# A change to a kernel

A Trainium2 kernel in raw Bass. Each change is traced through the code before it is run; then its result is given, and at the end why.

## The inputs

From the reference program:

~~~python
D_MODEL = 1024
BATCH = 1
SEQ = 512
DEPTH = 1
CTX_LEN = 256
GRID_W = 64
N_HEADS = 16
N_KV_HEADS = 4
GROUP = N_HEADS // N_KV_HEADS
HEAD_DIM = D_MODEL // N_HEADS
ATTN_WIDTH = N_HEADS * HEAD_DIM
KV_WIDTH = N_KV_HEADS * HEAD_DIM
WINDOW = 128
Q_BLOCK = 128
ROPE_BASE = 10000.0
CONV_WIDTH = D_MODEL
CONV_SIZE = 3
N_EXPERTS = 16
EXPERT_FF = D_MODEL
CAPACITY_FACTOR = 2
N_MOD = 6
IN_WIDTH = ATTN_WIDTH + 2 * KV_WIDTH + 3 * CONV_WIDTH + 2 * D_MODEL
EPS = 1e-6
NEG_INF = -1e30
GMLP_WIDTH = 768
GMLP_GROUPS = 4
GMLP_GROUP_DIM = GMLP_WIDTH // GMLP_GROUPS
GMLP_CHUNK = 128
HEAD_DIM_2 = 64
HEADS_PER_GROUP = 4
DILATED_GROUPS = ((128, 1), (512, 4), (2048, 16))
N_ATTN_GROUPS = 3
N_ATTN_HEADS = N_ATTN_GROUPS * HEADS_PER_GROUP
ATTN_WIDTH_2 = N_ATTN_HEADS * HEAD_DIM_2
ATTN_OUT_WIDTH = HEADS_PER_GROUP * HEAD_DIM_2
ATTN_BLOCK = 128
ROPE_THETA = 500000.0
ROT_DIM = HEAD_DIM_2 // 4
N_BRANCHES = 2
D_FF = 2816
CONV_WIDTH_2 = 3
_drawn_inputs = setup_inputs
def setup_inputs(seed=0):
    out = dict(first_inputs(seed))
    for name, value in second_inputs(seed + 1).items():
        if name != "x":
            out[name + "_2"] = value
    return out
def setup_inputs(seed=0):
    import zlib
    import numpy as np
    out = dict(_drawn_inputs(seed))
    spreads = {}
    factors = {'ctx': 3.696,
     'norm1_g': 5.212,
     'attn_sink': 8.0,
     'norm2_g': 6.415,
     'mix_norm_g_2': 4.801,
     'gmlp_norm_g_2': 8.0,
     'ffn_norm_g_2': 11.121,
     'conv_b_2': 31.946,
     'final_norm_g_2': 8.07}
    for name, (base, spread) in spreads.items():
        noise = np.random.default_rng([zlib.crc32(name.encode()), seed]).standard_normal(out[name].shape)
        drawn = base * np.exp(spread * noise) if base else spread * noise
        out[name] = jnp.asarray(drawn.astype(out[name].dtype))
    for name, factor in factors.items():
        out[name] = (out[name] * factor).astype(out[name].dtype)
    return out
~~~

## The kernel

This version passes the check below. Parts that the changes do not touch are left out, as marked.

~~~python
from contextlib import ExitStack
import numpy as np
import concourse.bass as bass
from concourse import mybir
P = 128
T = 512
D = 1024
L = 256
NE = 16
CAP = 64
FF = 2816
F32 = mybir.dt.float32
# ... lines 13 to 17 left out
AX = mybir.AxisListType
TWO_PI_INV = 0.15915494309189535
MAGIC = 12582912.0
C_COS, C_SIN, C_IOTA, C_FREQ, C_SIGN, C_ID = 0, 512, 1024, 1088, 1089, 1090
# ... lines 22 to 26 left out
def two_pi_parts():
    parts, rest = [], 2.0 * np.pi
# ... lines 29 to 34 left out
class Queues:
# ... lines 36 to 44 left out
    def wait(self, e, tokens):
        for t in tokens:
# ... lines 47 to 55 left out
            self.items[e].append(lambda sem=sem, value=value, e=e: self.eng[e].wait_ge(sem, value))
    def op(self, e, fn, *tokens, inc=True):
        self.wait(e, tokens)
        if inc:
            self.count[e] += 1
            sem = self.sem[e]
            self.items[e].append(lambda: fn(self.eng[e]).then_inc(sem, 1))
            return (e, sem, self.count[e])
        self.items[e].append(lambda: fn(self.eng[e]))
        return None
    def new_sem(self, name):
        return [name, self.ctx.enter_context(self.nc.semaphore(name)), 0]
    def dma(self, e, out, in_, s, *tokens):
        self.wait(e, tokens)
        s[2] += 16
        value, sem = s[2], s[1]
        self.items[e].append(lambda: self.eng[e].dma_start(out, in_).then_inc(sem, 16))
        return (s[0], sem, value)
    def load(self, out, in_, token):
        self.items["sp"].append(lambda: self.eng["sp"].dma_start(out, in_).then_inc(token[1], 16))
# ... lines 76 to 78 left out
def build(nc, a, out):
    with ExitStack() as top:
        q = Queues(nc, top)
        sc = ExitStack()
        def sb(name, cols, dt=F32, stack=top, parts=P):
            return stack.enter_context(nc.sbuf_tensor(name, [parts, cols], dt))
        ps = top.enter_context(nc.psum_tensor("ps", [P, 8 * 512], F32))
        def bank(b, lo=0, hi=512):
            return ps[:, b * 512 + lo:b * 512 + hi]
        free = {b: None for b in range(8)}
        def mm(o, l, r, start, stop, *tokens, inc=False):
            return q.op("pe", lambda e: e.matmul(o, l, r, start=start, stop=stop, skip_group_check=True),
                        *tokens, inc=inc)
        def tr(o, i, ident, *tokens, inc=False):
            return q.op("pe", lambda e: e.transpose(o, i, ident), *tokens, inc=inc)
        def act(o, i, f, *tokens, bias=None, scale=None, accum=None):
            kw = {}
            if bias is not None:
                kw["bias"] = bias
            if scale is not None:
                kw["scale"] = scale
            if accum is not None:
                kw["accum_out"] = accum
            return q.op("act", lambda e: e.activation(o, i, f, **kw), *tokens)
        def tt(o, x, y, op, *tokens, e="dve"):
            return q.op(e, lambda g: g.tensor_tensor(o, x, y, op), *tokens)
        def ts(o, x, s1, s2, op0, op1, *tokens, e="dve"):
            return q.op(e, lambda g: g.tensor_scalar(o, x, s1, s2, op0, op1), *tokens)
        def ts1(o, x, s1, op0, *tokens, e="dve"):
            return q.op(e, lambda g: g.tensor_scalar(o, x, s1, None, op0), *tokens)
        def stt(o, x, s, y, op0, op1, *tokens):
            return q.op("dve", lambda g: g.scalar_tensor_tensor(o, x, s, y, op0, op1), *tokens)
# ... lines 111 to 162 left out
        soon = []
# ... lines 164 to 170 left out
        lb = {"banks": [0, 1], "n": 0}
# ... lines 172 to 181 left out
        def lin_t(*args):
            for _ in lin_steps(*args):
                pass
        def lin_wide(s, hh, hl, N, evac, *tokens):
            ahead(s)
            nm = s.cols // P
# ... lines 188 to 202 left out
        def lin_steps(parts, hh, hl, N, evac, *tokens):
            nm = parts[0].cols // P
            tot = sum(s.nk for s in parts)
            bs = [None] * nm
            if len(parts) > 1:
                bs = [next_bank() for _ in range(nm)]
            base = 0
            for n, s in enumerate(parts):
                ahead(s)
                hi, lo, tok, i = s.split
                for m in range(nm):
                    if bs[m] is None:
                        bs[m] = next_bank()
                    o = bank(bs[m], 0, N)
                    for k in range(s.nk):
                        first, last = base + k == 0, base + k == tot - 1
                        c = slice(m * P, (m + 1) * P)
                        w = (free[bs[m]], tok) if k == 0 else ()
                        g = [t[base + k] if isinstance(t, dict) else t for t in tokens]
                        mm(o, hi[:, k, c], hh[:, base + k, 0:N], first, False, *w, *g)
                        mm(o, hi[:, k, c], hl[:, base + k, 0:N], False, False)
                        t = mm(o, lo[:, k, c], hh[:, base + k, 0:N], False, last,
                               inc=last or (k == s.nk - 1 and m == nm - 1))
                    if m == nm - 1:
                        wfree[i] = t
                    flush()
                    if last:
                        free[bs[m]] = evac(m, o, t)
                    yield
                base += s.nk
        def lin_units(s, hh, hl, N, evac, *tokens):
            prepare(s)
            hi, lo, tok, i = s.split
            for m in range(s.cols // P):
                b = next_bank()
                o = bank(b, 0, N)
                c = slice(m * P, (m + 1) * P)
                for k in range(s.nk):
                    g = [t[k] if isinstance(t, dict) else t for t in tokens]
                    mm(o, hi[:, k, c], hh[:, k, 0:N], k == 0, False, free[b], tok, *g)
                    mm(o, hi[:, k, c], hl[:, k, 0:N], False, False)
                    t = mm(o, lo[:, k, c], hh[:, k, 0:N], False, k == s.nk - 1, inc=k == s.nk - 1)
                    if k == s.nk - 1:
                        wfree[i] = t
                        free[b] = evac(m, o, t)
                        flush()
                    if k % 2:
                        advance()
                        if m == 0 and k == 1:
                            n = plan.index(s) + 1
                            if n < len(plan) and slabs.index(plan[n]) <= slabs.index(s) + 3:
                                soon.append(plan[n].steps)
                        yield
# ... lines 256 to 271 left out
        acc2 = sb("acc2", 512)
# ... lines 273 to 286 left out
        small = sb("small", 192)
        tb = sb("tb", 1540)
        state["tb"] = None
        X = sb("X", 4096)
        x_d = nc.dram_tensor("x_spill", (P, 4096), F32, kind="Internal").ap()
        s_sp = q.new_sem("s_sp")
# ... lines 293 to 302 left out
        ident = cst[:, C_ID:C_ID + 128]
        sc1 = ExitStack()
        wsp[:] = [[sb(f"wsp{i}{h}", 2048, F32R, sc1) for h in "hl"] for i in range(2)]
        H = sb("H", 8192, F32R, sc1)
# ... lines 307 to 311 left out
        tbr = sb("tbr", 512, F32R, sc1)
        mk = sb("mk", M_END1, BF16, sc1)
        Hh = H[:, 0:4096].rearrange("p (c t) -> p c t", t=T)
        Hl = H[:, 4096:8192].rearrange("p (c t) -> p c t", t=T)
# ... lines 316 to 345 left out
        free[0] = t_vt1
# ... lines 347 to 353 left out
        def mod_slab(s, n):
# ... lines 355 to 360 left out
            for h in range(2):
                t2 = tr(bank(b, 256 + 2 * h, 258 + 2 * h), mrow[:, h * P:(h + 1) * P], ident[0:2, 0:2], t,
                        inc=h == 1)
# ... lines 364 to 428 left out
        def apply(norm, src, gA, evac, *tokens, dst=None):
            N = norm.N
# ... lines 431 to 438 left out
        def split_to(hh, hl, done, gB=None, after=None):
            def f(c, o, t):
                N = o.shape[-1]
# ... lines 442 to 450 left out
        def sp_slab(w, k0, nk, c0, ncols=256):
# ... lines 452 to 502 left out
        free[5] = t_vt2
# ... lines 504 to 515 left out
        Q = KR[:, 6144:8192].rearrange("p (i t) -> p i t", t=T)
        Vx = V[:, 0:1024].rearrange("p (a n) -> p a n", n=256)
        Vc = V[:, 1024:1536].rearrange("p (a n) -> p a n", n=256)
        def twice(src, hi, lo, m, N, t):
            tr_ = tbr[:, 0:N]
            t0 = act(tr_, src, ACT.Copy, t, state.get("tbr"))
# ... lines 522 to 542 left out
        t_h = {}
        nx.tok = {0: state["tb"], 1: state["tb"]}
        apply(nx, Xv, gA1, split_to(Hh, Hl, t_h, sh1, after=t_ctx_done), t_gA)
# ... lines 546 to 549 left out
        def rope(o, t, cos, sin, mask, after):
# ... lines 551 to 553 left out
            t3 = tt(w, w, sin, ALU.mult, t1, t_cst, e="pool")
            t4 = tt(u, u, w, ALU.add, t2, t3, e="pool")
            return u, t4, t2
        t_kx = []
        def ev_k(m, o, t):
            u, t4, t2 = rope(o, t, cosT, sinT, half_turn, state.get("tb2"))
# ... lines 560 to 576 left out
        def scores(g, b, jj, t_q):
            lo_, hi_ = max(0, b - 1) * P, min(4, b + 2) * P
            W = hi_ - lo_
# ... lines 580 to 583 left out
            t_pn, S_ = [], {}
            for i in range(2):
                idx = 2 * jj + i
                h = 4 * g + idx
                if i:
                    w0, c0 = 4 * 512, 3 * 512 + 256
                else:
                    w0, c0 = 3 * 512 - W, 3 * 512
                S0, S1 = ps[:, w0:w0 + W], ps[:, c0:c0 + 256]
                qa = Q[:, idx, b * P:(b + 1) * P]
# ... lines 594 to 603 left out
            for i in range(2):
                h, S = S_[i]
                mx = sm[:, base + i:base + i + 1]
                t = q.op("dve", lambda e, mx=mx, S=S: e.reduce_max(mx, S, axis=AX.X), t, p_free[pn])
            for i in range(2):
                h, S = S_[i]
                mx, nm = sm[:, base + i:base + i + 1], sm[:, 16 + base + i:17 + base + i]
                su, es = sm[:, 32 + base + i:33 + base + i], sm[:, 48 + base + i:49 + base + i]
# ... lines 612 to 617 left out
        def normalise(job):
            g, b, jj, pn, lo_, nch, t_pn = job
            base, W, pb = 8 * pn, nch * P, pbuf[pn]
            for i in range(2):
                su, es = sm[:, 32 + base + i:33 + base + i], sm[:, 48 + base + i:49 + base + i]
# ... lines 623 to 625 left out
        def turn_p(job):
            g, b, jj, pn, lo_, nch, t_pn = job
# ... lines 628 to 630 left out
            for c0 in range(0, nt, 2):
                bk = 6 + (c0 // 2) % 2
                for c in range(c0, min(nt, c0 + 2)):
                    for i in range(2):
                        p0 = c * P if i == 0 else (c + 2) % nt * P
                        t = tr(bank(bk, (c - c0) * 256 + i * P, (c - c0) * 256 + (i + 1) * P),
                               pb[:, i, p0:p0 + P], ident, t_pn, free[bk],
                               inc=c == min(nt, c0 + 2) - 1 and i == 1)
# ... lines 639 to 645 left out
        def values(job):
            g, b, jj, pn, lo_, nch, t_pn, t_ev = job
            ob = bank(5, 0, P)
# ... lines 649 to 693 left out
        def q_units(g, m):
            def ev_q(_, o, t):
                u, t4, t2 = rope(o, t, cosT, sinT, half_turn, state.get("tb2"))
                def parts():
                    yield
                    t0 = act(tbr[:, :], u, ACT.Copy, t4, state.get("tbr"), scale=0.125)
                    for par in range(2):
                        r = slice(64 * par, 64 * par + 64)
                        i = 2 * m + par
                        t1 = act(Q[0:64, i, :], u[r, :], ACT.Copy, t4, state.get(("scores", m)), scale=0.125)
                    yield
                    for par in range(2):
                        r = slice(64 * par, 64 * par + 64)
                        i = 2 * m + par
                        t3 = stt(Q[64:128, i, :], u[r, :], 0.125, tbr[r, :].bitcast(F32), ALU.mult, ALU.subtract,
                                 t0, state.get(("scores", m)))
                    state["tbr"] = t3
                    state["tb2"] = [t1, t3]
                    t_q[g, m] = [t1, t3]
# ... lines 713 to 729 left out
        for _ in q_units(0, 0):
# ... lines 731 to 733 left out
        fill = fills()
        scored = turned = None
        for g in range(4):
            for n in range(8):
                new = scores(g, n % 4, n // 4, t_q[g, n // 4])
# ... lines 739 to 744 left out
                turned = turn_p(scored) if scored else None
# ... lines 746 to 748 left out
                scored = new
                next(fill, None)
        for _ in fill:
# ... lines 752 to 765 left out
        for c in range(8):
            t1 = act(yh[:, c, :], yf[:, c, :], ACT.Copy, t_y[c], state["scores"])
            t_ys[c] = tt(yl[:, c, :], yf[:, c, :], yh[:, c, :].bitcast(F32), ALU.subtract, t1, state["scores"])
        t_reload = q.dma("act", X[:, :], x_d, s_sp, t_ys[7], t_spill)
        t_conv = t_att
        lb["banks"] = [0, 1, 2, 3, 4, 5, 6]
        sg = tb[:, 0:1024].rearrange("p (m t) -> p m t", t=T)
        Mv = M[:, :].rearrange("p (c t) -> p c t", t=T)
        def gate_pair(sl, hh, hl, toks, put, Hh=Hh, Hl=Hl, hook=None):
            for n in range(len(sl)):
# ... lines 776 to 782 left out
                lin_t([sl[n][0]], Hh, Hl, T, ev_g)
                if hook and n == len(sl) - 1:
                    hook()
                lin_t([sl[n][1]], hh, hl, T, ev_p, toks)
# ... lines 787 to 793 left out
        t_gA2 = stt(gA2[:, :], modv[:, 32:40, 0], 1.0, n2g, ALU.add, ALU.mult, t_mod)
        g1c, sh2, g2c = modv[:, 16:24, 0], modv[:, 24:32, 0], modv[:, 40:48, 0]
        t_o = {}
        for c in range(8):
            t1 = act(yh[:, c, :], oT[:, c, :], ACT.Copy, t_gc, t_oT[c])
            t_o[c] = tt(yl[:, c, :], oT[:, c, :], yh[:, c, :].bitcast(F32), ALU.subtract, t1, t_gc)
        t_mh = {}
        def split_m(c):
            t1 = act(Hh[:, c, :], Mv[:, c, :], ACT.Copy, state["h_done"], t_m[c])
            t_mh[c] = tt(Hl[:, c, :], Mv[:, c, :], Hh[:, c, :].bitcast(F32), ALU.subtract, t1)
        posi = A[:, 2048:2560].bitcast(I32)
        s_pos = q.new_sem("s_pos")
        t_pos = q.dma("act", posi, a["positions_2"].to_broadcast([P, T]), s_pos, t_o[7])
        cos2, sin2 = cst[:, C_COS:C_COS + 512], cst[:, C_SIN:C_SIN + 512]
        ang, tn, nh, nl = (A[:, 512 * i:512 * i + 512] for i in range(4))
        def trig():
            t = cp(ang, posi, t_pos, t_o[7])
            t = ts1(ang, ang, cst[:, C_FREQ:C_FREQ + 1], ALU.mult, t, t_cst)
            yield
            t = ts1(tn, ang, TWO_PI_INV, ALU.mult, t)
            yield
            t = ts1(tn, tn, MAGIC, ALU.add, t)
            yield
            t = ts1(tn, tn, MAGIC, ALU.subtract, t)
            yield
            t = ts(nh, tn, 1.0 / 2048, MAGIC, ALU.mult, ALU.add, t)
            yield
            t = ts(nh, nh, MAGIC, 2048.0, ALU.subtract, ALU.mult, t)
            yield
            t = tt(nl, tn, nh, ALU.subtract, t)
            yield
            for cpart in two_pi_parts():
                for nn in (nh, nl):
                    t = stt(ang, nn, -cpart, ang, ALU.mult, ALU.add, t)
                    yield
            t = ts(ang, ang, float(np.float32(3.1415925)), float(np.float32(-3.1415925)), ALU.min, ALU.max, t)
            yield
# ... lines 831 to 834 left out
            t_sn = ts1(sin2, sin2, cst[:, C_SIGN:C_SIGN + 1], ALU.mult, t_cs)
# ... lines 836 to 838 left out
        def put_second(c, o, s, t, tg):
            t = tt(s, o, s, ALU.mult, t, tg)
            for _ in range(4):
                next(trig_steps, None)
# ... lines 843 to 852 left out
        for _ in trig_steps:
            pass
# ... lines 855 to 868 left out
        rx.append((sb("rx6", 2048, F32, sc2), q.new_sem("slotx6")))
# ... lines 870 to 875 left out
        aft_v = [t_att, state["tb2"], state["tbr"], state["scores"]]
# ... lines 877 to 888 left out
        for pr in range(8):
# ... lines 890 to 892 left out
            for k in range(4):
                for e in (2 * pr, 2 * pr + 1):
                    s_exp.setdefault((e, "d"), []).append(xslab(wd[e], 2 * k))
        s_wr = q.new_sem("s_wr")
        t_wr = q.dma("act", wr[:, :].rearrange("p (k e) -> p k e", e=16),
# ... lines 898 to 901 left out
        for k in range(8):
            t = mm(ps[0:16, 5 * 512:5 * 512 + 1], wrv[:, k, :], sh2[:, k:k + 1], k == 0, k == 7, t_wr, t_mod,
                   free[5], inc=k == 7)
        lbias = small[0:16, 96:97]
        t_lb = free[5] = cp(lbias, ps[0:16, 5 * 512:5 * 512 + 1], t)
# ... lines 907 to 909 left out
        lb["banks"] = [0, 1, 2, 3]
        rt = {}
        def turn_x(c):
            b = 4 + c % 2
            for i in range(4):
                t = tr(bank(b, i * P, (i + 1) * P), Xv[:, c, i * P:(i + 1) * P], ident, t_X[c], free[b], inc=i == 3)
            v = bank(b).rearrange("p (i d) -> p i d", d=P)
            hi, lo = (h[:, :, c * P:(c + 1) * P] for h in htv)
            t0 = act(hi, v, ACT.Copy, t, t_ga)
            rt["ht"] = free[b] = tt(lo, v, hi.bitcast(F32), ALU.subtract, t0, t_ga)
            rt["lg"] = mm(ps[0:16, 6 * 512:7 * 512], wrgv[:, c, :], Xv[:, c, :], c == 0, c == 7, t_wrg,
                          free[6], inc=c == 7)
        for n in range(4):
            def ev_o(m, o, t):
                c = 2 * n + m
                t_X[c] = stt(Xv[:, c, :], o, g1c[:, c:c + 1], Xv[:, c, :], ALU.mult, ALU.add, t, t_reload)
                n2.add(c, Xv[:, c, :], t_X[c])
                late.append(lambda: turn_x(c))
                return t_X[c]
            lin_t([s_wo[n]], Hh, Hl, T, ev_o, t_mh)
        t_p1 = wfree[s_wo[3].split[3]]
        last_p1.append(t_p1)
# ... lines 932 to 937 left out
        t = tt(lgT, ps[0:16, 6 * 512:7 * 512], rs[0:16, :], ALU.mult, rt["lg"], n2.done, last_p1)
        free[6] = t
        t = ts1(lgT, lgT, lbias, ALU.add, t, t_lb)
        b = 4
        for i in range(4):
            t = tr(bank(b, i * 16, i * 16 + 16), lgT[:, i * P:(i + 1) * P], ident[0:16, 0:16], t, free[b], inc=i == 3)
        af3 = af[:, 0:64].rearrange("p (i e) -> p i e", e=16)
        lg = bank(b, 0, 64).rearrange("p (i e) -> p i e", e=16)
        mx4, sm4 = small[:, 64:68], small[:, 68:72]
        t = q.op("dve", lambda e: e.reduce_max(mx4, lg, axis=AX.X), t)
        t = tt(af3, lg, mx4.unsqueeze(2).to_broadcast([P, 4, 16]), ALU.subtract, t, aft_v)
        free[b] = t
        t = act(af[:, 0:64], af[:, 0:64], ACT.Exp, t)
        t = q.op("dve", lambda e: e.reduce_sum(sm4, af3, axis=AX.X), t)
        t = q.op("dve", lambda e: e.reciprocal(sm4, sm4), t)
        t_af = tt(af3, af3, sm4.unsqueeze(2).to_broadcast([P, 4, 16]), ALU.mult, t)
        for i in range(4):
            t = tr(ps[0:16, 6 * 512 + i * P:6 * 512 + (i + 1) * P], af[:, i * 16:(i + 1) * 16], ident, t_af, free[6],
                   inc=i == 3)
        for i in range(4):
            t2 = tr(bank(5, i * P, (i + 1) * P), rs[:, i * P:(i + 1) * P], ident, n2.done, free[5], inc=i == 3)
        t3 = act(rth[:, :], bank(5), ACT.Copy, t2, last_p1)
        wk = [XE[0:16, 2048:2560], XE[0:16, 2560:3072]]
        sel, slo = XE[0:16, 3072:3584], XE[0:16, 3584:4096]
        m8 = small[0:16, 72:80]
        t = cp(wk[0], ps[0:16, 6 * 512:7 * 512], t, last_p1)
        free[6] = t
# ... lines 965 to 968 left out
        t = ts1(sel, wk[0], 0.0, ALU.is_lt, t)
# ... lines 970 to 972 left out
        t_rt = free[5] = tt(rtl[:, :], bank(5), rth[:, :].bitcast(F32), ALU.subtract, t3, aft_v)
        for i in range(4):
            t = tr(bank(6, i * 16, (i + 1) * 16), slo[:, i * P:(i + 1) * P], ident[0:16, 0:16], t_slo, free[6],
                   inc=i == 3)
        t_slt = cp(slt[:, :], bank(6, 0, 64), t, aft_v)
        free[6] = t_slt
# ... lines 979 to 987 left out
        def gather(part4):
# ... lines 989 to 993 left out
            for i in range(4):
                for part in (rth, rtl):
                    t = mm(bank(b, 0, 256), part[:, i * P:(i + 1) * P], Gq[:, i, :], i == 0 and part is rth,
                           i == 3 and part is rtl, t_rt, tg, free[b], inc=i == 3 and part is rtl)
            t_r = free[b] = act(Rs, bank(b, 0, 256), ACT.Copy, t, t_R[0])
            for c in range(8):
                b = next_bank()
                for i in range(4):
                    for part in range(2):
                        t = mm(bank(b, 0, 256), htv[part][:, i, c * P:(c + 1) * P], Gq[:, i, :],
                               i == 0 and part == 0, i == 3 and part == 1, t_ht, tg, free[b],
                               inc=i == 3 and part == 1)
                o = XEb[n][:, c, :]
                free[b] = stt(o, bank(b, 0, 256), gA2[:, c:c + 1], Rs, ALU.mult, ALU.mult, t, t_r,
                              t_e.get(4 * part4 - 5), t_slt)
                t_xe[part4, c] = act(o, o, ACT.Identity, free[b], bias=sh2[:, c:c + 1])
            t_R[0] = [free[b]]
            t_Gf[part4] = t
        lb["banks"] = [0, 1, 2, 3]
# ... lines 1013 to 1015 left out
        def gate_rows(pr):
            g4 = gr[:, :].rearrange("p (i e j) -> p i e j", e=2, j=64)
            t0 = onehot(g4, 2 * pr, 2, gr_st["free"])
            t0 = tt(g4, g4, af3[:, :, 2 * pr:2 * pr + 2].unsqueeze(3).to_broadcast([P, 4, 2, 64]), ALU.mult, t0)
            def pe():
                for i in range(4):
                    t = tr(bank(7, i * P, (i + 1) * P), gr[:, i * P:(i + 1) * P], ident, t0, free[7], inc=i == 3)
# ... lines 1023 to 1034 left out
        def expert(e):
            n = e % 2
            res = {}
            for which, b in (("g", n), ("u", 2 + n)):
                for k in range(8):
                    s = s_exp[e, which][k // 2]
                    for h in range(2):
                        t = mm(bank(b)[64 * h:64 * h + 64, :], XEb[e // 4 % 2][:, k, e % 4 * 64:(e % 4 + 1) * 64],
                               s.raw[:, k % 2, h * 512:(h + 1) * 512], k == 0, k == 7,
                               s.token, free[b], t_xe[e // 4, k], inc=k % 2 == 1 and h == 1)
                    s.released = t
                res[which] = t
            t_e[e] = t
            t1 = act(sil[n], bank(n), ACT.Silu, res["g"], sil_free[n])
            free[n] = t1
            t2 = tt(hsv[n], bank(2 + n), sil[n], ALU.mult, t1, res["u"], hs_free[n])
# ... lines 1051 to 1053 left out
        def turn(e, t2):
            n = e % 2
            for c in range(4):
                t = tr(bank(4, c * P, (c + 1) * P), hsv[n][:, c * P:(c + 1) * P], ident, t2, free[4], inc=c == 3)
# ... lines 1058 to 1061 left out
        def down(pr, toks):
            for k in range(8):
                for dh in range(2):
                    for n in range(2):
                        s = s_exp[2 * pr + n, "d"][k // 2]
                        t = mm(bank(5 + dh)[64 * n:64 * n + 64, :], hTv[n][:, k % 4, k // 4, :],
                               s.raw[:, k % 2, dh * 512:(dh + 1) * 512], k == 0, k == 7,
                               s.token, toks[n], free[5 + dh],
                               inc=(k % 2 == 1 and dh == 1) or k == 7)
# ... lines 1071 to 1075 left out
            t2 = act(Yv[n][:, 512:1024], bank(6), ACT.Copy, t, Y_free[n])
# ... lines 1077 to 1079 left out
        def combine(pr, bs=(7,), hook=None):
            for c in range(8):
                b = bs[c % len(bs)]
                t = mm(bank(b), Yv[pr % 2][:, c * P:(c + 1) * P], GT[:, (pr % 2) * 512:(pr % 2) * 512 + 512], True, True,
                       t_Y[pr], gated[pr], free[b],
                       inc=True)
                free[b] = t_X2[c] = stt(Xv[:, c, :], bank(b), g2c[:, c:c + 1], Xv[:, c, :], ALU.mult, ALU.add, t)
# ... lines 1087 to 1090 left out
        for pr in range(8):
# ... lines 1092 to 1096 left out
            if pr in (1, 2, 4):
                lb["banks"] = [1, 3, 5, 6]
# ... lines 1099 to 1120 left out
        free[0] = t
# ... lines 1122 to 1128 left out
        H = sb("H2", 8192, F32R, sc3)
        Hh = H[:, 0:4096].rearrange("p (c t) -> p c t", t=T)
        Hl = H[:, 4096:8192].rearrange("p (c t) -> p c t", t=T)
# ... lines 1132 to 1134 left out
        def sp3(w, k0, nk, c0, ncols=256):
            s = slab(rows(w, k0, nk, c0, ncols), nk, ncols, pool=slots)
            plan.append(s)
# ... lines 1138 to 1142 left out
        s_qk2, s_g1 = [], []
        for jj in range(2):
            s_qk2.append([[sp3(w_in2, 0, 8, o + 256 * g + 128 * jj, 128) for o in (1536, 2304)] for g in range(3)])
            s_g1 += [sp3(w_in2, 0, 8, 4864 + 256 * n) for n in (2 * jj, 2 * jj + 1)]
# ... lines 1147 to 1150 left out
        for half in range(2):
            o0 = 1408 * half
            ups = []
            for n in range(6):
                w = 256 if n < 5 else 128
                ups.append((sp3(wup, 0, 8, o0 + 256 * n, w), sp3(wup, 0, 8, FF + o0 + 256 * n, w)))
            s_up.append(ups)
            s_dn.append([(sp3(wdn, 11 * half, 6, 256 * n), sp3(wdn, 11 * half + 6, 5, 256 * n)) for n in range(4)])
        lb["banks"] = [0, 1, 2, 3, 4, 5, 6, 7]
        gg = gA1
        t_gg = tt(gg[:, :], fng, mixg, ALU.mult, t_rs2)
        t_h = {}
# ... lines 1163 to 1165 left out
        apply(nf, Xv, gg, split_to(Hh, Hl, t_h, after=p2), t_gg)
        t_N = {}
        for c in range(8):
            t_N[c] = stt(Xv[:, c, :], Xv[:, c, :], fng[:, c:c + 1], rs1, ALU.mult, ALU.mult, state["apply"], t_Xr[c])
        state["tb"].append(t_N[7])
        scm = ExitStack()
        M2 = sb("M2", 4096, F32, scm)
        Mv = M2[:, :].rearrange("p (c t) -> p c t", t=T)
# ... lines 1174 to 1186 left out
        t_gl = q.dma("act", gb[:, :], a["gmlp_norm_g_2"].to_broadcast([P, 768]), s_g, p2)
        t_gl = q.dma("act", ws[:, :].rearrange("p (g s) -> p g s", s=P), a["w_spatial_2"][0].rearrange("g t s -> t g s"), s_g)
        t_gl = q.dma("act", bs[:, :], a["b_spatial_2"].rearrange("o g t -> o (g t)").to_broadcast([P, 512]), s_g)
        t_ws = []
        for g in range(4):
            t_ws.append(q.op("pool", lambda e, g=g: e.affine_select(
                out=ws[:, g * P:(g + 1) * P], in_=ws[:, g * P:(g + 1) * P], compare_op=ALU.is_ge, fill=0.0,
# ... lines 1194 to 1197 left out
        for n in range(3):
# ... lines 1199 to 1202 left out
            if n:
                lin_t([s_u[n]], Hh, Hl, T, ev_gu, t_h)
            else:
                lin_wide(s_u[n], Hh, Hl, T, ev_gu, t_h)
        b = next_bank()
        for g in range(4):
            t = tr(bank(b, g * P, (g + 1) * P), ws[:, g * P:(g + 1) * P], ident, t_ws[g], free[b], inc=g == 3)
        t_wsT = cp(wsT[:, :], bank(b), t, p2)
        free[b] = t_wsT
        t_v = {}
        for n in range(3):
            def ev_gv(i, o, t):
                t_v[i] = act(vgv[:, i, 256 * n:256 * n + 256], o, ACT.Gelu, t, p2)
                return t_v[i]
            lin_n(s_va[n], Hh, Hl, [slice(i * P, (i + 1) * P) for i in range(4)], ev_gv, t_h)
        rv = small[:, 80:84]
        t_vn = {}
        for i in range(4):
            t = act(tb[:, 0:768], vgv[:, i, :], ACT.Square, t_v[i], state["tb"], accum=rv[:, i:i + 1])
            t = ts(rv[:, i:i + 1], rv[:, i:i + 1], 1.0 / 768, 1e-6, ALU.mult, ALU.add, t)
            t = act(rv[:, i:i + 1], rv[:, i:i + 1], ACT.Sqrt, t)
            t = q.op("dve", lambda e, i=i: e.reciprocal(rv[:, i:i + 1], rv[:, i:i + 1]), t)
            t_vn[i] = stt(vgv[:, i, :], vgv[:, i, :], rv[:, i:i + 1], gb[:, :], ALU.mult, ALU.mult, t, t_gl)
        t_ya = {}
        tbf = {}
        for c in range(6):
            b = next_bank()
            pieces = {0: [(0, 128, 0)], 1: [(0, 64, 0), (64, 64, 1)], 2: [(0, 128, 1)]}[c % 3]
            for i in range(4):
                for p0, np_, dg in pieces:
                    g = 2 * (c // 3) + dg
                    o = ps[p0:p0 + np_, b * 512 + i * P:b * 512 + (i + 1) * P]
                    t = mm(o, vgv[:, i, c * P + p0:c * P + p0 + np_], wsT[:, g * P:(g + 1) * P], True, True,
                           free[b], t_vn[i], t_wsT, inc=i == 3)
            o = tb[:, (c % 2) * 512:(c % 2) * 512 + 512]
            tm = []
            for p0, np_, dg in pieces:
                g = 2 * (c // 3) + dg
                r = slice(p0, p0 + np_)
                tm.append(tt(o[r, :].rearrange("p (i t) -> p i t", t=P), bank(b)[r, :].rearrange("p (i t) -> p i t", t=P),
                             bs[r, g * P:(g + 1) * P].unsqueeze(1).to_broadcast([np_, 4, P]), ALU.add, t, t_gl,
                             t_vn[3], tbf.get(c % 2)))
            free[b] = tm
            t0 = tbf[c % 2] = tt(ugv[:, c, :], ugv[:, c, :], o, ALU.mult, tm, t_u[c])
            t1 = act(yahv[:, c, :], ugv[:, c, :], ACT.Copy, t0, p2)
            t_ya[c] = tt(yalv[:, c, :], ugv[:, c, :], yahv[:, c, :].bitcast(F32), ALU.subtract, t1, p2)
        state["tb"] = [t_vn[3], tbf[0], tbf[1]]
        scg.close()
        prev.clear()
        t_m = {}
        def put_a(c, o, s, t, tg):
            t_m[c] = tt(Mv[:, c, :], o, s, ALU.mult, t, tg, p2)
            return t_m[c], t_m[c]
        gate_pair(s_g0, yahv, yalv, t_ya, put_a, Hh=Hh, Hl=Hl)
        state["tb"] = [prev[("sg", 0)], prev[("sg", 1)]]
        t_gm = [wfree[s_g0[3][1].split[3]], state["tb"]]
        scy.close()
        m2_d = nc.dram_tensor("m2_spill", (P, 4096), F32, kind="Internal").ap()
        t_xs = q.dma("act", x_d, X[:, :], s_sp, [t_N[c] for c in range(8)], t_reload)
        t_ms = q.dma("act", m2_d, M2[:, :], s_sp, [t_m[c] for c in range(8)])
        scm.close()
        t_gm = [t_gm, t_ms]
        scm = ExitStack()
        ybh = sb("ybh", 1024, F32R, scm)
        ybl = sb("ybl", 1024, F32R, scm)
        sca = ExitStack()
        q2 = sb("q2", 3072, F32R, sca)
        k2h = sb("k2h", 3072, F32R, sca)
        k2l = sb("k2l", 3072, F32R, sca)
        va = sb("va", 1024, F32, sca)
# ... lines 1273 to 1280 stand in the diff
        t_idb2 = cp(idb2[:, :], ident, t_gm)
        turn8 = list(range(8, 16)) + list(range(8)) + list(range(16, 32))
        q2v = q2[:, :].rearrange("p (g i t) -> p g i t", g=3, i=2)
        k2hv = k2h[:, :].rearrange("p (g i t) -> p g i t", g=3, i=2)
        k2lv = k2l[:, :].rearrange("p (g i t) -> p g i t", g=3, i=2)
        ropes = {"tb": state["tb"], "tbr": None, "scores": None}
        def rope2(o, t):
            w, u = tb[:, 0:512], tb[:, 512:1024]
            t1 = q.op("dve", lambda e: e.stream_shuffle(w, o, turn8), t, ropes["tb"], t_gm)
            t2 = tt(u, o, cos2, ALU.mult, t, ropes["tb"], t_cs)
            t3 = tt(w, w, sin2, ALU.mult, t1, t_sn, e="pool")
            t4 = tt(u, u, w, ALU.add, t2, t3, e="pool")
            return u, t4, t2
        vav = va[:, :].rearrange("p (i n) -> p i n", n=256)
        vrv = vr[:, :].rearrange("p (r g n) -> p r g n", r=4, g=2)
        t_v2 = []
        lin_n(s_v2[0], Hh, Hl, [slice(i * P, (i + 1) * P) for i in range(4)],
              lambda i, o, t: t_v2.append(act(vav[:, i, :], o, ACT.Copy, t, t_gm)) or t_v2[-1], t_h)
        for g in range(2):
# ... lines 1300 to 1395 stand in the diff
                def ev(m, o, t):
# ... lines 1397 to 1437 stand in the diff
        ml = MH[:, 4096:8192].rearrange("p (c t) -> p c t", t=T)
        t_mh = {}
        t_h_done = wfree[:]
        def put_b(c, o, t):
            s_ = sg1[:, c, :]
            t0 = tt(s_, o, s_, ALU.mult, t, t_sg1[c])
            t = tt(s_, Mv[:, c, :], s_, ALU.add, t0, t_mr)
            t1 = act(mh[:, c, :], s_, ACT.Copy, t, p3)
            t_mh[c] = tt(ml[:, c, :], s_, mh[:, c, :].bitcast(F32), ALU.subtract, t1, p3, e="pool")
            return t0
        lin_t([s_bb], ybhv, yblv, T, put_b, t_y2)
        t_reload = q.dma("act", X[:, :], x_d, s_sp, t_mh[7], t_xs)
        t_ga = t_h_done
        t_X3 = {}
        lb["banks"] = [0, 1, 2, 3, 4, 5, 6]
        n3 = Norm(7, tb[:, 1024:1536])
        for n in range(4):
            def ev_o2(m, o, t):
                c = 2 * n + m
                t_X3[c] = tt(Xv[:, c, :], o, Xv[:, c, :], ALU.add, t, t_reload)
                n3.add(c, Xv[:, c, :], t_X3[c])
                return t_X3[c]
            if n:
                lin_t([s_wo2[n]], mh, ml, T, ev_o2, t_mh)
            else:
                lin_wide(s_wo2[n], mh, ml, T, ev_o2, t_mh)
        t_wo2 = wfree[s_wo2[3].split[3]]
        t_h3 = {}
        n3.root(tb[:, 1024:1536])
        apply(n3, Xv, ffng, split_to(Hh, Hl, t_h3, after=t_ga), t_X3[7])
        scm.close()
        scf = ExitStack()
        hfh = sb("hfh", 5632, F32R, scf)
        hfl = sb("hfl", 5632, F32R, scf)
        hfhv = hfh[:, :].rearrange("p (c t) -> p c t", t=T)
        hflv = hfl[:, :].rearrange("p (c t) -> p c t", t=T)
        as_ = sb("as_", 2 * 514, F32, scf)
        av = as_[:, :].rearrange("p (m t) -> p m t", t=514)
        ac = sb("ac", 1024, F32, scf)
        acv = ac[:, :].rearrange("p (m t) -> p m t", t=T)
        t_a0 = q.op("pool", lambda e: e.memset(av[:, :, 0:2], 0.0), t_wo2)
        prev.clear()
        hf_free = t_wo2
        for half in range(2):
            t_hf = {}
            for n in range(6):
                def ev_a(m, o, t):
                    c = 11 * half + 2 * n + m
                    z = av[:, m, :]
                    t0 = act(z[:, 2:514], o, ACT.Copy, t, t_a0, prev.get(("cv", m)), t_wo2)
                    y = acv[:, m, :]
                    t = ts1(y, z[:, 0:512], cw2[:, c:c + 1], ALU.mult, t0, prev.get(("g", m)), t_wo2)
                    t = stt(y, z[:, 1:513], cw2[:, 22 + c:23 + c], y, ALU.mult, ALU.add, t)
                    t = stt(y, z[:, 2:514], cw2[:, 44 + c:45 + c], y, ALU.mult, ALU.add, t)
                    prev[("cv", m)] = t
                    prev[("a", m)] = act(y, y, ACT.Gelu, t, bias=cb2[:, c:c + 1])
                    return t0
                def ev_v(m, o, t):
                    c = 2 * n + m
                    y = acv[:, m, :]
                    t0 = tt(y, y, o, ALU.mult, t, prev[("a", m)])
                    t1 = act(hfhv[:, c, :], y, ACT.Copy, t0, hf_free)
                    t2 = tt(hflv[:, c, :], y, hfhv[:, c, :].bitcast(F32), ALU.subtract, t1, hf_free)
                    prev[("g", m)] = t2
                    t_hf[c] = t2
                    return t0
                (lin_t if n or half else lambda p, *r: lin_wide(p[0], *r))([s_up[half][n][0]], Hh, Hl, T, ev_a, t_h3)
                lin_t([s_up[half][n][1]], Hh, Hl, T, ev_v)
            n4 = Norm(7, tb[:, 1024:1536])
            for n in range(4):
                def ev_d(m, o, t):
                    c = 2 * n + m
                    t_X3[c] = tt(Xv[:, c, :], o, Xv[:, c, :], ALU.add, t, state["apply"])
                    if half:
                        n4.add(c, Xv[:, c, :], t_X3[c])
                    return t_X3[c]
                lin_t(list(s_dn[half][n]), hfhv, hflv, T, ev_d, t_hf)
            hf_free = wfree[s_dn[half][3][1].split[3]]
# ... lines 1516 to 1525 left out
        for c0 in (0, 4):
            for i in range(4):
                b = next_bank()
                for c in range(c0, c0 + 4):
                    t = tr(bank(b, (c - c0) * P, (c - c0 + 1) * P), Xv[:, c, i * P:(i + 1) * P], ident, t_F[c],
                           free[b], inc=c == c0 + 3)
                o = ov[:, i, c0 * P:c0 * P + 512]
                t = cp(o, bank(b), t, hf_free) if i % 2 else act(o, bank(b), ACT.Copy, t, hf_free)
                free[b] = t
                tk_out.append((i, c0, t))
        sc3.close()
        for s in slabs:
            toks = [s.after] if s.after else []
            if s.prev is not None:
                toks.append(s.prev.released)
                assert s.prev.released is not None
            q.wait("sp", [t for t in toks if t is not None])
            dst = s.slot[0][:, 0:s.nk * s.cols].rearrange("p (k n) -> p k n", n=s.cols)
            q.load(dst, s.src, s.token)
        for i, c0, te in tk_out:
            c = slice(c0 * P, c0 * P + 512)
            t = q.dma("sp", out[0, i * P:(i + 1) * P, c], ov[:, i, c], s_out, te)
# ... lines 1548 to 1550 left out
        def _(e):
            q.emit("sp")
        @block.scalar
        def _(e):
            q.emit("act")
        @block.vector
        def _(e):
            q.emit("dve")
        @block.gpsimd
        def _(e):
            q.emit("pool")
        @block.tensor
        def _(e):
# ... lines 1564 to 1596 left out
def kernel(**inputs):
    import concourse.bacc as _bacc
    from concourse.bass_utils import run_bass_kernel_spmd as _run
# ... lines 1600 to 1609 left out
~~~

## The check

Each version is built for the chip and then run in the instruction-level simulator with its race detector on. The run must end, and the outputs must be finite and agree with the reference within bounds. A version can fail by a data race, a semaphore race, a deadlock, NaN or inf, wrong values, a read of memory that it has not written, or a refusal by the build. The simulator fills memory that was never written with NaN and refuses most reads of bytes that still belong to an earlier tile.

## Change 1, to the kernel above

~~~diff
--- before.py
+++ after.py
@@ -1273,8 +1273,8 @@
         vr = sb("vr", 2048, F32, sca)
         mk2 = sb("mk2", M_END2, BF16, sca)
         idb2 = sb("idb2", 128, BF16, sca)
-        tbr2 = sb("tbr2", 512, F32R, sca)
-        pp = sb("pp", 1536, F32, sca)
+        tbr2 = acc2[:, :].bitcast(F32R)
+        pp = [sb(f"pp{i}", 1536, F32, sca) for i in range(2)]
         pT2 = sb("pT2", 1536, F32, sca)
         s_mask2 = q.new_sem("s_mask2")
         t_mask2 = q.dma("pool", mk2[:, :], a["const_c"], s_mask2, t_gm)
@@ -1300,96 +1300,112 @@
             lin_n(s_v2[1 + g], Hh, Hl, [slice(r, T, 4) for r in range(4)],
                   lambda r, o, t, g=g: t_v2.append(act(vrv[:, r, g, :], o, ACT.Copy, t, t_gm)) or t_v2[-1], t_h)
         pT2v = pT2[:, :].rearrange("p (c i n) -> p c i n", c=6, i=2)
-        ppv = pp[:, :].rearrange("p (i n) -> p i n", n=768)
+        ppv = [p_[:, :].rearrange("p (i n) -> p i n", n=768) for p_ in pp]
         ybhv = ybh[:, :].rearrange("p (c t) -> p c t", t=T)
         yblv = ybl[:, :].rearrange("p (c t) -> p c t", t=T)
         t_yb = {}
-        used2 = {"p": t_gm, "pT": t_gm}
+        used2 = {("p", 0): t_gm, ("p", 1): t_gm, "pT": t_gm}
         sg1 = Xv
         t_sg1 = {}
         def queries(g, o, t):
             u, t4, t2 = rope2(o, t)
-            t0 = act(tbr2[:, :], u, ACT.Copy, t4, ropes["tbr"], t_gm, scale=0.125)
-            for i in range(2):
-                r = slice(64 * i, 64 * i + 64)
-                t1 = act(q2v[0:64, g, i, :], u[r, :], ACT.Copy, t4, ropes["scores"], t_gm, scale=0.125)
-                t3 = stt(q2v[64:128, g, i, :], u[r, :], 0.125, tbr2[r, :].bitcast(F32), ALU.mult, ALU.subtract,
-                         t0, ropes["scores"], t_gm)
-            ropes["tb"], ropes["tbr"] = [t1, t3], t3
-            t_qk.append([t1, t3])
+            def parts():
+                yield
+                t0 = act(tbr2[:, :], u, ACT.Copy, t4, ropes["tbr"], t_gm, scale=0.125)
+                for i in range(2):
+                    r = slice(64 * i, 64 * i + 64)
+                    t1 = act(q2v[0:64, g, i, :], u[r, :], ACT.Copy, t4, ropes["scores"], t_gm, scale=0.125)
+                yield
+                for i in range(2):
+                    r = slice(64 * i, 64 * i + 64)
+                    t3 = stt(q2v[64:128, g, i, :], u[r, :], 0.125, tbr2[r, :].bitcast(F32), ALU.mult, ALU.subtract,
+                             t0, ropes["scores"], t_gm)
+                ropes["tb"], ropes["tbr"] = [t1, t3], t3
+                t_qk.append([t1, t3])
+            soon.append(parts())
             return t2
         def keys(g, o, t):
             u, t4, t2 = rope2(o, t)
-            t0 = act(tbr2[:, :], u, ACT.Copy, t4, ropes["tbr"], t_gm)
-            for i in range(2):
-                r = slice(64 * i, 64 * i + 64)
-                for half in (slice(0, 64), slice(64, 128)):
-                    t1 = act(k2hv[half, g, i, :], u[r, :], ACT.Copy, t4, ropes["scores"], t_gm)
-                    t3 = tt(k2lv[half, g, i, :], u[r, :], tbr2[r, :].bitcast(F32), ALU.subtract, t0,
-                            ropes["scores"], t_gm)
-            ropes["tb"], ropes["tbr"] = [t1, t3], t3
-            t_qk.append([t1, t3])
+            def parts():
+                yield
+                t0 = act(tbr2[:, :], u, ACT.Copy, t4, ropes["tbr"], t_gm)
+                for i in range(2):
+                    r = slice(64 * i, 64 * i + 64)
+                    for half in (slice(0, 64), slice(64, 128)):
+                        t1 = act(k2hv[half, g, i, :], u[r, :], ACT.Copy, t4, ropes["scores"], t_gm)
+                yield
+                for i in range(2):
+                    r = slice(64 * i, 64 * i + 64)
+                    for half in (slice(0, 64), slice(64, 128)):
+                        t3 = tt(k2lv[half, g, i, :], u[r, :], tbr2[r, :].bitcast(F32), ALU.subtract, t0,
+                                ropes["scores"], t_gm)
+                ropes["tb"], ropes["tbr"] = [t1, t3], t3
+                t_qk.append([t1, t3])
+            soon.append(parts())
             return t2
         def scores2(r, jj):
-            res = []
             for i in range(2):
-                sbk = 2 + 2 * i
-                S0 = bank(sbk)
+                s0, s1 = (4 * 512, 3 * 512 + 256) if i else (2 * 512, 3 * 512)
+                S0 = ps[:, s0:s0 + 512]
                 qa = q2v[:, 0, i, r:T:4]
-                mm(S0, qa, k2hv[:, 0, i, :], True, False, t_qk, free[sbk], free[sbk + 1])
+                mm(S0, qa, k2hv[:, 0, i, :], True, False, t_qk, free[2 + 2 * i], free[3])
                 mm(S0, qa, k2lv[:, 0, i, :], False, False)
                 mm(S0, idb2[:, :], mk2[:, M2_0 + 3 - r:M2_0 + 515 - r], False, True, t_mask2, t_idb2)
                 for g in (1, 2):
-                    S1 = bank(sbk + 1, (g - 1) * P, g * P)
+                    S1 = ps[:, s1 + (g - 1) * P:s1 + g * P]
                     qa = q2v[:, g, i, r:T:4]
                     mm(S1, qa, k2hv[:, g, i, r:T:4], True, False)
                     mm(S1, qa, k2lv[:, g, i, r:T:4], False, False)
                     mo = M2_1 if g == 1 else M2_2
                     t = mm(S1, idb2[:, :], mk2[:, mo:mo + P], False, True, inc=g == 2)
-                res.append(t)
             ropes["scores"] = t
-            return res
-        def softmax2(toks):
             t_pn = []
+            S_ = [ps[:, 1024:1792], ps[:, 1792:2560]]
             for i in range(2):
-                sbk = 2 + 2 * i
-                S = ps[:, sbk * 512:sbk * 512 + 768]
-                mx, nm, su = small[:, 96 + i:97 + i], small[:, 98 + i:99 + i], small[:, 100 + i:101 + i]
-                t = q.op("dve", lambda e, mx=mx, S=S: e.reduce_max(mx, S, axis=AX.X), toks[i])
-                t = ts1(nm, mx, -1.0, ALU.mult, t, used2["p"])
-                t = act(ppv[:, i, :], S, ACT.Exp, t, used2["p"], bias=nm, accum=su)
-                free[sbk] = free[sbk + 1] = t
-                t_pn.append(t)
+                n = 6 * (r % 2) + i
+                mx = small[:, 96 + n:97 + n]
+                t = q.op("dve", lambda e, mx=mx, S=S_[i]: e.reduce_max(mx, S, axis=AX.X), t)
             for i in range(2):
-                su = small[:, 100 + i:101 + i]
+                n = 6 * (r % 2) + i
+                mx, nm, su = small[:, 96 + n:97 + n], small[:, 98 + n:99 + n], small[:, 100 + n:101 + n]
+                t = ts1(nm, mx, -1.0, ALU.mult, t, used2["p", r % 2])
+                t1 = act(ppv[r % 2][:, i, :], S_[i], ACT.Exp, t, used2["p", r % 2], bias=nm, accum=su)
+                free[2 + 2 * i] = free[3] = t1
+                t_pn.append(t1)
+            return t_pn
+        def normalise2(r, t_pn):
+            for i in range(2):
+                n = 6 * (r % 2) + i
+                su = small[:, 100 + n:101 + n]
                 t = q.op("dve", lambda e, su=su: e.reciprocal(su, su), t_pn[i])
-                t_pn[i] = ts1(ppv[:, i, :], ppv[:, i, :], su, ALU.mult, t)
+                t_pn[i] = ts1(ppv[r % 2][:, i, :], ppv[r % 2][:, i, :], su, ALU.mult, t)
             return t_pn
-        def turn2(t_pn):
+        def turn2(r, t_pn):
             t_ev = []
             for c0 in (0, 2, 4):
                 bk = 6 + (c0 // 2) % 2
                 for c in (c0, c0 + 1):
                     for i in range(2):
+                        p0 = c * P if i == 0 else (c + 2) % 6 * P
                         t = tr(bank(bk, (c - c0) * 256 + i * P, (c - c0) * 256 + (i + 1) * P),
-                               ppv[:, i, c * P:(c + 1) * P], ident, t_pn, free[bk], inc=c == c0 + 1 and i == 1)
+                               ppv[r % 2][:, i, p0:p0 + P], ident, t_pn, free[bk], inc=c == c0 + 1 and i == 1)
                 t2 = act(pT2[:, c0 * 256:c0 * 256 + 512], bank(bk), ACT.Copy, t, used2["pT"])
                 free[bk] = t2
                 t_ev.append(t2)
-            used2["p"] = t
+            used2["p", r % 2] = t
             return t_ev
         def values2(r, jj, t_ev):
-            ob = bank(1, 0, P)
+            ob = bank(5, 0, P)
             for c in range(6):
                 for i in range(2):
                     col = (2 * jj + i) * 64
                     vv = vav[:, c, col:col + 64] if c < 4 else vrv[:, r, c - 4, col:col + 64]
                     t = mm(ob[64 * i:64 * i + 64, :], vv, pT2v[:, c, i, :], c == 0, c == 5, t_ev[c // 2], t_v2,
-                           free[1], inc=c == 5 and i == 1)
+                           free[5], inc=c == 5 and i == 1)
             used2["pT"] = t
             t1 = act(ybhv[:, jj, r:T:4], ob, ACT.Copy, t, t_gm)
             t = tt(yblv[:, jj, r:T:4], ob, ybhv[:, jj, r:T:4].bitcast(F32), ALU.subtract, t1, t_gm)
-            free[1] = t
+            free[5] = t
             t_yb[jj] = t
         def gates1():
             for n in range(4):
@@ -1397,41 +1413,50 @@
                     c = 2 * n + m
                     t_sg1[c] = act(sg1[:, c, :], o, ACT.Sigmoid, t, t_xs)
                     return t_sg1[c]
-                yield from lin_steps([s_g1[n]], Hh, Hl, T, ev)
+                yield from lin_units(s_g1[n], Hh, Hl, T, ev)
         fill = gates1()
         scored = turned = None
+        lb["banks"] = [0, 1]
         for jj in range(2):
-            lb["banks"] = [0, 1]
             t_qk = []
             for g in range(3):
-                lin_t([s_qk2[jj][g][0]], Hh, Hl, T, lambda m, o, t, g=g: queries(g, o, t), t_h)
-                lin_t([s_qk2[jj][g][1]], Hh, Hl, T, lambda m, o, t, g=g: keys(g, o, t), t_h)
-                if g == 0 and turned:
+                for _ in lin_units(s_qk2[jj][g][0], Hh, Hl, T, lambda m, o, t, g=g: queries(g, o, t), t_h):
+                    pass
+                if turned and g < 2:
                     values2(*turned)
-                    turned = scored[:2] + (turn2(scored[2]),)
+                    turned = scored[:2] + (turn2(scored[0], scored[2]),) if scored else None
                     scored = None
-                if g == 1 and turned:
-                    values2(*turned)
-                    turned = None
-            lb["banks"] = [0]
+                for _ in lin_units(s_qk2[jj][g][1], Hh, Hl, T, lambda m, o, t, g=g: keys(g, o, t), t_h):
+                    pass
+            for _ in range(4):
+                next(fill)
             for r in range(4):
                 toks = scores2(r, jj)
+                next(fill, None)
+                next(fill, None)
+                toks = normalise2(r, toks)
                 if turned:
                     values2(*turned)
-                turned = scored[:2] + (turn2(scored[2]),) if scored else None
-                scored = (r, jj, softmax2(toks))
-                next(fill)
-        values2(*turned)
-        values2(*(scored[:2] + (turn2(scored[2]),)))
+                turned = None
+                new = (r, jj, toks)
+                if r < 3 or jj == 0:
+                    next(fill, None)
+                turned = scored
+                scored = new
+                if turned:
+                    turned = turned[:2] + (turn2(turned[0], turned[2]),)
         for _ in fill:
             pass
+        values2(*turned)
+        values2(*(scored[:2] + (turn2(scored[0], scored[2]),)))
+        t_sc = ropes["scores"]
         sca.close()
         t_y2 = t_yb
         p3 = [t_yb[1], used2["pT"], t_gm, ropes["tb"]]
         state["tb"] = ropes["tb"]
         M2 = sb("M2b", 4096, F32, scm)
         Mv = M2[:, :].rearrange("p (c t) -> p c t", t=T)
-        t_mr = q.dma("act", M2[:, :], m2_d, s_sp, t_ms, p3)
+        t_mr = q.dma("act", M2[:, :], m2_d, s_sp, t_ms, t_sc)
         lb["banks"] = [0, 1, 2, 3, 4, 5, 6, 7]
         MH = sb("MH", 8192, F32R, scm)
         mh = MH[:, 0:4096].rearrange("p (c t) -> p c t", t=T)
~~~

### Trace

1. The diff in order:
   - `tbr2` becomes a bitcast view of `acc2` (512 columns), and `pp` becomes two 1536-column buffers.
   - `used2` gets keys `("p",0)` and `("p",1)`.
   - `queries`/`keys` defer their copies into `parts()` on `soon`.
   - `scores2` moves to columns 1024:2560 (banks 2, 3, 4) and absorbs max and exp. `small` 96 to 107 is used.
   - `normalise2` is split out. `turn2` takes `r` and permutes chunks for i=1.
   - `values2` moves to bank 5.
   - `gates1` and the q/k projections use `lin_units`, and the loop is re-pipelined.
   - `t_mr` waits on `t_sc` instead of `p3`.

2. Space. `pp` adds 6144 bytes and `tbr2` returns 2048, so 4096 bytes net per partition. The full allocation list is left out, so no total can be formed.

3. `acc2` as scratch. Its width is 512 F32, equal to the old `tbr2`. The new writer is `act(tbr2[:, :], u, ..., ropes["tbr"], t_gm)`, before the `stt`/`tt` that reads it under a wait on `t0`. The other uses of `acc2` are left out. The printed order is that `nf` finished before `Hh` was produced, and `t_gm` follows matmuls on `Hh`. The next norm is `n3`, which begins after `t_X3[0]`, hence after `t_mh`, `t_y2`, the scores and `t_qk`. The view carries F32R to ACT and is read back bitcast to F32, legal as before.

4. Layout of scores. i=0: `S0` 1024..1535 (bank 2), `S1` 1536..1791 (lower half of bank 3). i=1: `s0=2048` (bank 4), `s1=1792`, giving 1792..2047 (upper half of bank 3). `S_[0]` is 1024:1792 and `S_[1]` is 1792:2560, both 768 wide. No single matmul crosses a bank.

5. Does a start in bank 3 destroy a live sum? The Trainium skill's PSUM page says a first matmul clears written-bits over the whole bank in the quadrants it writes, not data. The groups g=1, g=2 for i=0 each end before the next starts, and those of i=1 follow. No group is open across another start.

6. Do two engines meet in bank 3? Both `reduce_max` calls wait on the last matmul's `t` (the second through DVE's queue). `exp` for i=0 waits on `ts1`, whose DVE count is above both maxima. Thus DVE has left banks 2 to 4 before ACT reads. The next `scores2` waits on `free[2]`, `free[3]`, then on `free[4]` through `free[2 + 2 * i]`. `free[3]` holds the later exp. That closes collision and overwrite.

7. Permutation for i=1. The stored row is [S1 | S0]. `(c + 2) % 6 * P` gives c=0: 256, c=3: 640, c=4: 0, c=5: 128. Chunks 0..3 are S0 and 4, 5 are S1, matching `vav` for c<4 and `vrv` for c-4. The values agree.

8. `small`. For r even, mx 96,97; nm 98,99; su 100,101. For r odd, 102 to 107. No column is shared. `exp` waits on `used2["p", r % 2]`, whose transposes waited on the normalised rows, so su is not overwritten before its reciprocal. Later users of columns 102 to 107 in left-out lines cannot be checked.

9. Pipeline, jj=0. r=0: scored=(0). r=1: turned becomes (0) and `turn2(0)` runs. r=2: exp into `pp[0]` waits on that turn; `values2(0)`, then `turn2(1)`. r=3: `values2(1)`, `turn2(2)`, scored=(3). jj=1, g=0: `values2(2)`, `turn2(3)`, scored None. g=1: `values2(3)`, turned None through the conditional. r=0 starts clean. The end runs `values2(2)`, then turn and values of 3. Each turn follows the preceding values call, so the single `pT2` is protected by `used2["pT"]`. All eight (r, jj) pairs appear once.

10. Does the fill overrun its slabs? A gate slab has 2 values of m and yields at k=1,3,5,7, so 8 yields; four slabs give 32. jj=0 takes 4 + 4·3 = 16, exactly slabs 0 and 1. jj=1 takes 4 + 3·3 + 2 = 15, total 31, and `for _ in fill` finishes. The bare `next(fill)` never meets exhaustion. Slab order q/k(0), g1[0..1], q/k(1), g1[2..3] matches the plan, so weights are consumed in load order.

11. Are deferred parts issued in time? Each needs three resumptions. After a query's evacuation at k=7 come one `advance()` there and three in the key unit (k=1,3,5) before its own evacuation: four. If each advance steps every entry of `soon`, `ropes["tb"]` is fresh when `rope2` reads it. After the last keys come one plus the four `next(fill)` calls: five, so `t_qk` holds all six entries before `scores2(0, jj)`. The body of `advance` is left out. A variant that steps only the head could leave `tb` overwritten or `t_qk` short. The passing `q_units` uses the same generator shape, but its spacing is not printed; this place stays partly open.

12. Second-pass overwrites. Part writes to `q2`/`k2` at jj=1 wait on `ropes["scores"]`, read when the part runs, by then the r=3, jj=0 matmul. jj=0 parts have all run before `t_qk = []` is rebound, given step 11.

13. `t_mr` with only `t_sc`. After `sca.close()`, `M2b` (16384 bytes) starts where `q2` did, after `ybh` and `ybl`. `q2` spans 0 to 12288 and `k2h` to 24576, so M2b covers `q2` and 4096 bytes of `k2h`. Their only readers are score matmuls; `t_sc` is the last of them, and the TensorE page says matmuls complete in program order. Their writers are behind `t_qk`. `va`, `vr` are beyond it.

14. `MH` takes 16384 to 49152: rest of `k2h`, `k2l` (to 36864), `va` (40960), `vr` (49152). Its writers in `put_b` wait on `p3`, which holds `t_yb[1]` and `used2["pT"]`, behind the final values matmuls. `pp`, `pT2` lie above.

15. Bank 5 for `values2` waits on `free[5]`, and the lines set it after the DVE read. Projections are held to banks 0 and 1, transposes to 6 and 7. No overlap.

16. Weighing. Arithmetic, banks, rotation and slab order agree. The riskiest new access is the early `M2b` reload, closed by `t_sc = ropes["scores"]` and the 16 KiB extent. The residual risks are the resumption count of `soon` and 4 KiB of space. The forecast is a pass.

Verdict before the run: it passes the check (chance of passing: 77 in 100).

### Result

The version passed the check.

## Why change 1 passed

A near version failed with a data race:

~~~text
RaceCondition: Single-core race (core 0)
WRITE(pp) without proper synchronization with prior op READ(pp) which is PE instruction #5676, but this WRITE is only synchronized with PE instructions through #5657.
Prior Instruction I-12481 :  PE Matmult wait:S[s_dve]>=1163 out=[dt.float32@ps_set+3072:[[4096, 128], [1, 128]]] in=[dt.float32@cst_set+1090:[[1218, 128], [1, 128]], dt.float32@pp_set:[[1536, 128], [1, 128]]] start_tensor_calc=True stop_tensor_calc=True is_transpose=True tile_size=(128, 128) tile_position=(0, 0) 
[cut]
~~~

From that version to this one (the hunks that bear on the fault; one other is left out):

~~~diff
--- before.py
+++ after.py
@@ -1274,6 +1274,6 @@
         mk2 = sb("mk2", M_END2, BF16, sca)
         idb2 = sb("idb2", 128, BF16, sca)
-        tbr2 = sb("tbr2", 512, F32R, sca)
-        pp = sb("pp", 1536, F32, sca)
+        tbr2 = acc2[:, :].bitcast(F32R)
+        pp = [sb(f"pp{i}", 1536, F32, sca) for i in range(2)]
         pT2 = sb("pT2", 1536, F32, sca)
         s_mask2 = q.new_sem("s_mask2")
@@ -1301,9 +1301,9 @@
                   lambda r, o, t, g=g: t_v2.append(act(vrv[:, r, g, :], o, ACT.Copy, t, t_gm)) or t_v2[-1], t_h)
         pT2v = pT2[:, :].rearrange("p (c i n) -> p c i n", c=6, i=2)
-        ppv = pp[:, :].rearrange("p (i n) -> p i n", n=768)
+        ppv = [p_[:, :].rearrange("p (i n) -> p i n", n=768) for p_ in pp]
         ybhv = ybh[:, :].rearrange("p (c t) -> p c t", t=T)
         yblv = ybl[:, :].rearrange("p (c t) -> p c t", t=T)
         t_yb = {}
-        used2 = {"p": t_gm, "pT": t_gm}
+        used2 = {("p", 0): t_gm, ("p", 1): t_gm, "pT": t_gm}
         sg1 = Xv
         t_sg1 = {}
@@ -1363,20 +1363,23 @@
             S_ = [ps[:, 1024:1792], ps[:, 1792:2560]]
             for i in range(2):
-                mx = small[:, 96 + i:97 + i]
+                n = 6 * (r % 2) + i
+                mx = small[:, 96 + n:97 + n]
                 t = q.op("dve", lambda e, mx=mx, S=S_[i]: e.reduce_max(mx, S, axis=AX.X), t)
             for i in range(2):
-                mx, nm, su = small[:, 96 + i:97 + i], small[:, 98 + i:99 + i], small[:, 100 + i:101 + i]
-                t = ts1(nm, mx, -1.0, ALU.mult, t, used2["p"])
-                t1 = act(ppv[:, i, :], S_[i], ACT.Exp, t, used2["p"], bias=nm, accum=su)
+                n = 6 * (r % 2) + i
+                mx, nm, su = small[:, 96 + n:97 + n], small[:, 98 + n:99 + n], small[:, 100 + n:101 + n]
+                t = ts1(nm, mx, -1.0, ALU.mult, t, used2["p", r % 2])
+                t1 = act(ppv[r % 2][:, i, :], S_[i], ACT.Exp, t, used2["p", r % 2], bias=nm, accum=su)
                 free[2 + 2 * i] = free[3] = t1
                 t_pn.append(t1)
             return t_pn
-        def normalise2(t_pn):
+        def normalise2(r, t_pn):
             for i in range(2):
-                su = small[:, 100 + i:101 + i]
+                n = 6 * (r % 2) + i
+                su = small[:, 100 + n:101 + n]
                 t = q.op("dve", lambda e, su=su: e.reciprocal(su, su), t_pn[i])
-                t_pn[i] = ts1(ppv[:, i, :], ppv[:, i, :], su, ALU.mult, t)
+                t_pn[i] = ts1(ppv[r % 2][:, i, :], ppv[r % 2][:, i, :], su, ALU.mult, t)
             return t_pn
-        def turn2(t_pn):
+        def turn2(r, t_pn):
             t_ev = []
             for c0 in (0, 2, 4):
@@ -1386,9 +1389,9 @@
                         p0 = c * P if i == 0 else (c + 2) % 6 * P
                         t = tr(bank(bk, (c - c0) * 256 + i * P, (c - c0) * 256 + (i + 1) * P),
-                               ppv[:, i, p0:p0 + P], ident, t_pn, free[bk], inc=c == c0 + 1 and i == 1)
+                               ppv[r % 2][:, i, p0:p0 + P], ident, t_pn, free[bk], inc=c == c0 + 1 and i == 1)
                 t2 = act(pT2[:, c0 * 256:c0 * 256 + 512], bank(bk), ACT.Copy, t, used2["pT"])
                 free[bk] = t2
                 t_ev.append(t2)
-            used2["p"] = t
+            used2["p", r % 2] = t
             return t_ev
         def values2(r, jj, t_ev):
@@ -1432,5 +1435,5 @@
                 next(fill, None)
                 next(fill, None)
-                toks = normalise2(toks)
+                toks = normalise2(r, toks)
                 if turned:
                     values2(*turned)
@@ -1442,9 +1445,9 @@
                 scored = new
                 if turned:
-                    turned = turned[:2] + (turn2(turned[2]),)
+                    turned = turned[:2] + (turn2(turned[0], turned[2]),)
         for _ in fill:
             pass
         values2(*turned)
-        values2(*(scored[:2] + (turn2(scored[2]),)))
+        values2(*(scored[:2] + (turn2(scored[0], scored[2]),)))
         t_sc = ropes["scores"]
         sca.close()
~~~

The easiest place to break is the lifetime of the softmax rows. In the new loop `scores2(r, jj)` issues its exp, and `normalise2` its scaling, before the end of the trip issues `turn2` on the previous trip's rows. Two trips' rows are therefore live together.

`act(ppv[r % 2][:, i, :], S_[i], ACT.Exp, t, used2["p", r % 2], ...)` keeps this right. At r=1 it writes `pp[1]` while `turn2` of r=0 reads `pp[0]`. At r=2 it returns to `pp[0]` and waits for the last transpose of r=0, issued at the end of r=1.

The near version had one `pp` and one `used2["p"]`. At r=1 that token could not cover the transposes of r=0, which were not yet issued. Its message names a write of `pp` ordered with PE only through #5657 and a transpose read, #5676.

The gap of 19 fits r=1: three fill steps of 6 matmuls after the last score matmul, then the first transpose. Output offset 3072 is bank 6, column 0, the c=0, i=0 transpose. The writer, exp or normalising `ts1`, is not named; it is likely r=1's. The rule, that a write must be synchronized with another engine's earlier read of the same bytes, comes from the message.

The trace in hindsight. The forecast was right. Step 9 decided it: it gave r=1 a turn of slot 0 and put r=2's exp into `pp[0]` behind that turn. It did not say outright that one buffer would fail, and step 16 called the `M2b` reload the riskiest access instead.

The recounts hold: 32 fill yields, 16 plus 15 taken, 4096 bytes net, and `MH` from 16384 to 49152.

Step 11 rested on the left-out body of `advance`, step 2 on the unseen allocation list, step 3 on the left-out uses of `acc2`, and step 8 on left-out users of `small`. The pass settles these for the checker only; the chip is not run.

To carry over. When a software pipeline moves the next trip's producer ahead of the previous trip's consumer, check that the buffer has a slot for each live trip and that the free token for a slot comes from a read already issued when the producer takes it.
